# Opening of the even layer: order of the initial loads on the SP queue and of the first projection steps

A Trainium2 kernel in Tile, reviewed for correctness before it was run.

## The reference

~~~python
import math
import jax
import jax.numpy as jnp
from jax import lax
import numpy as np
D_MODEL = 1024
BATCH = 1
SEQ = 256
DEPTH = 2
GRID_W = 64
CTX_LEN = 256
EPS = 1e-6
NEG_INF = -1e30
N_MOD = 6
D_FF = 4 * D_MODEL
ROPE_BASE = 10000.0
HY_WIDTH = D_MODEL // 2
HY_SHORT = 3
HY_EMB = 33
HY_BANDS = (HY_EMB - 1) // 2
HY_HIDDEN = 64
HY_TARGET = 1e-2
HY_FAST_PCT = 0.3
HY_SLOW_PCT = 1.5
HY_MIN_DECAY = -math.log(HY_TARGET) / HY_SLOW_PCT
HY_MAX_DECAY = -math.log(HY_TARGET) / HY_FAST_PCT
ATT_HEADS = 8
ATT_KV_HEADS = 2
ATT_GROUP = ATT_HEADS // ATT_KV_HEADS
HEAD_DIM = 64
ATT_WIDTH = ATT_HEADS * HEAD_DIM
KV_WIDTH = ATT_KV_HEADS * HEAD_DIM
WINDOW = 128
BLOCK = 128
EV_IN = 3 * HY_WIDTH + ATT_WIDTH + 2 * KV_WIDTH
EV_OUT = HY_WIDTH + ATT_WIDTH
RET_HEADS = 4
RET_DK = D_MODEL // RET_HEADS
RET_DV = 2 * RET_DK
RET_CHUNK = 128
RET_QK = RET_HEADS * RET_DK
RET_V = RET_HEADS * RET_DV
OD_IN = 2 * RET_QK + 3 * RET_V
OD_OUT = RET_V
N_EVEN = (DEPTH + 1) // 2
N_ODD = DEPTH // 2
kernel_name = 'hybrid_hyena_swa_retention_dit'
def rms_norm(x, g):
    xf = x.astype(jnp.float32)
    y = xf * lax.rsqrt(jnp.mean(xf * xf, axis=-1, keepdims=True) + EPS)
    return (y * g.astype(jnp.float32)).astype(x.dtype)
def modulate(h, shift, scale):
    return h * (1 + scale) + shift
def sq_relu_mlp(h, w1, w2):
    return jnp.square(jax.nn.relu(h @ w1)) @ w2
def rotate_half(x, cos, sin):
    x1, x2 = jnp.split(x, 2, axis=-1)
    return jnp.concatenate([x1 * cos - x2 * sin, x2 * cos + x1 * sin], axis=-1)
def rope_2d(x, pos_row, pos_col):
    half, quarter = HEAD_DIM // 2, HEAD_DIM // 4
    inv = ROPE_BASE ** (-jnp.arange(quarter, dtype=jnp.float32) / quarter)
    parts = []
    for xa, pos in ((x[..., :half], pos_row), (x[..., half:], pos_col)):
        ang = pos[:, None] * inv[None, :]
        parts.append(rotate_half(xa, jnp.cos(ang)[:, None, :].astype(x.dtype), jnp.sin(ang)[:, None, :].astype(x.dtype)))
    return jnp.concatenate(parts, axis=-1)
def rope_1d(x, pos):
    inv = ROPE_BASE ** (-jnp.linspace(0.0, 1.0, RET_DK // 2, dtype=jnp.float32))
    ang = pos[:, None] * inv[None, :]
    return rotate_half(x, jnp.cos(ang), jnp.sin(ang))
def short_conv(u, w, b):
    L = u.shape[1]
    up = jnp.pad(u, ((0, 0), (1, 1), (0, 0)))
    return up[:, :L] * w[0] + up[:, 1:L + 1] * w[1] + up[:, 2:] * w[2] + b
def hyena_filter_freq(L, w1, b1, w2, b2, w3, freq, decay):
    f32 = jnp.float32
    t = (jnp.arange(L, dtype=f32) / L)[:, None]
    bands = jnp.linspace(1e-4, HY_BANDS - 1, HY_BANDS, dtype=f32)
    ang = 2.0 * math.pi * t * bands[None, :]
    z = jnp.concatenate([t, jnp.cos(ang), -jnp.sin(ang)], axis=-1)
    fr = freq.astype(f32)
    hid = jnp.sin(fr * (z @ w1.astype(f32) + b1.astype(f32)))
    hid = jnp.sin(fr * (hid @ w2.astype(f32) + b2.astype(f32)))
    h = (hid @ w3.astype(f32)).reshape(L, 2, HY_WIDTH)
    h = h * jnp.exp(-t[:, :, None] * jnp.abs(decay.astype(f32))[None])
    h_pos, h_neg = h[:, 0], h[1:, 1]
    norm = jnp.sqrt(jnp.sum(h_pos * h_pos, axis=0) + jnp.sum(h_neg * h_neg, axis=0))
    h_circ = jnp.concatenate([h_pos, jnp.zeros((1, HY_WIDTH), f32), h_neg[::-1]], axis=0) / norm
    return jnp.fft.rfft(h_circ, axis=0)
def hyena(u, conv_w, conv_b, bias, filt):
    L = u.shape[1]
    x0, x1, v = jnp.split(short_conv(u, conv_w, conv_b), 3, axis=-1)
    z = v * x1
    hf = hyena_filter_freq(L, *filt)
    zf = jnp.fft.rfft(z.astype(jnp.float32), n=2 * L, axis=1)
    y = jnp.fft.irfft(zf * hf[None], n=2 * L, axis=1)[:, :L].astype(z.dtype)
    return x0 * (y + z * bias)
def softmax_with_sink(s, sink):
    col = jnp.broadcast_to(sink, s.shape[:-1] + (1,))
    return jax.nn.softmax(jnp.concatenate([s, col], axis=-1), axis=-1)[..., :-1]
def latent_window_attention(q, k, v, k_c, v_c, sink):
    B, S = q.shape[:2]
    nb = S // BLOCK
    n_win = 3 * BLOCK
    scale = HEAD_DIM ** -0.5
    qb = q.reshape(B, nb, BLOCK, ATT_KV_HEADS, ATT_GROUP, HEAD_DIM)
    def band(t):
        tp = jnp.pad(t, ((0, 0), (BLOCK, BLOCK), (0, 0), (0, 0))).reshape(B, nb + 2, BLOCK, ATT_KV_HEADS, HEAD_DIM)
        return jnp.concatenate([tp[:, :-2], tp[:, 1:-1], tp[:, 2:]], axis=2)
    kw, vw = band(k), band(v)
    q_off = jnp.arange(BLOCK)[:, None]
    k_off = jnp.arange(n_win)[None, :] - BLOCK
    key_pos = jnp.arange(nb)[:, None, None] * BLOCK + k_off[None]
    valid = (jnp.abs(q_off - k_off) <= WINDOW)[None] & (key_pos >= 0) & (key_pos < S)
    s_loc = jnp.einsum('bnqkgd,bnskd->bkgnqs', qb, kw).astype(jnp.float32) * scale
    s_loc = jnp.where(valid, s_loc, NEG_INF)
    s_ctx = jnp.einsum('bnqkgd,bckd->bkgnqc', qb, k_c).astype(jnp.float32) * scale
    sink_b = sink.astype(jnp.float32).reshape(1, ATT_KV_HEADS, ATT_GROUP, 1, 1, 1)
    p = softmax_with_sink(jnp.concatenate([s_loc, s_ctx], axis=-1), sink_b).astype(v.dtype)
    o = (jnp.einsum('bkgnqs,bnskd->bnqkgd', p[..., :n_win], vw)
         + jnp.einsum('bkgnqc,bckd->bnqkgd', p[..., n_win:], v_c))
    return o.reshape(B, S, ATT_WIDTH)
def context_attention(q_c, k_c, v_c, sink):
    B, Lc = q_c.shape[:2]
    qg = q_c.reshape(B, Lc, ATT_KV_HEADS, ATT_GROUP, HEAD_DIM)
    s = jnp.einsum('bqkgd,bskd->bkgqs', qg, k_c).astype(jnp.float32) * HEAD_DIM ** -0.5
    p = softmax_with_sink(s, sink.astype(jnp.float32).reshape(1, ATT_KV_HEADS, ATT_GROUP, 1, 1)).astype(v_c.dtype)
    return jnp.einsum('bkgqs,bskd->bqkgd', p, v_c).reshape(B, Lc, ATT_WIDTH)
def even_mixer(h_c, h_l, w_in, w_out, conv_w, conv_b, hy_w1, hy_b1, hy_w2, hy_b2, hy_w3, hy_freq,
               hy_decay, hy_bias, sink, pos_row, pos_col, need_ctx_out):
    filt = (hy_w1, hy_b1, hy_w2, hy_b2, hy_w3, hy_freq, hy_decay)
    i_q = 3 * HY_WIDTH
    i_k = i_q + ATT_WIDTH
    i_v = i_k + KV_WIDTH
    def heads(p):
        B, L, _ = p.shape
        return (p[..., i_q:i_k].reshape(B, L, ATT_HEADS, HEAD_DIM),
                p[..., i_k:i_v].reshape(B, L, ATT_KV_HEADS, HEAD_DIM),
                p[..., i_v:].reshape(B, L, ATT_KV_HEADS, HEAD_DIM))
    p_l = h_l @ w_in
    p_c = h_c @ w_in
    q_l, k_l, v_l = heads(p_l)
    q_c, k_c, v_c = heads(p_c)
    q_l = rope_2d(q_l, pos_row, pos_col)
    k_l = rope_2d(k_l, pos_row, pos_col)
    y_l = jnp.concatenate([hyena(p_l[..., :i_q], conv_w, conv_b, hy_bias, filt),
                           latent_window_attention(q_l, k_l, v_l, k_c, v_c, sink)], axis=-1) @ w_out
    y_c = None
    if need_ctx_out:
        y_c = jnp.concatenate([hyena(p_c[..., :i_q], conv_w, conv_b, hy_bias, filt),
                               context_attention(q_c, k_c, v_c, sink)], axis=-1) @ w_out
    return y_c, y_l
def chunk_retention(q, k, v, state, log_gamma):
    B, H, L, _ = q.shape
    n = L // RET_CHUNK
    idx = jnp.arange(RET_CHUNK, dtype=jnp.float32)
    diff = idx[:, None] - idx[None, :]
    dmask = jnp.exp(jnp.where(diff >= 0, diff[None] * log_gamma[:, None, None], -jnp.inf))
    xi = jnp.exp((idx + 1)[None, :] * log_gamma[:, None])[..., None]
    zeta = jnp.exp((RET_CHUNK - 1 - idx)[None, :] * log_gamma[:, None])[..., None]
    g_chunk = jnp.exp(RET_CHUNK * log_gamma)[:, None, None]
    def to_chunks(t):
        return t.reshape(B, H, n, RET_CHUNK, t.shape[-1]).transpose(2, 0, 1, 3, 4)
    def step(R, inp):
        qn, kn, vn = inp
        inner = jnp.einsum('bhid,bhjd->bhij', qn, kn) * dmask
        o = jnp.einsum('bhij,bhje->bhie', inner, vn) + jnp.einsum('bhid,bhde->bhie', qn * xi, R)
        R = g_chunk * R + jnp.einsum('bhjd,bhje->bhde', kn * zeta, vn)
        return R, o
    state, o = lax.scan(step, state, (to_chunks(q), to_chunks(k), to_chunks(v)))
    return o.transpose(1, 2, 0, 3, 4).reshape(B, H, L, RET_DV), state
def retention_direction(q_c, k_c, v_c, q_l, k_l, v_l, log_gamma):
    B, H, Lc = q_c.shape[:3]
    Ll = q_l.shape[2]
    pos_c = jnp.arange(Lc, dtype=jnp.float32)
    pos_l = Lc + jnp.arange(Ll, dtype=jnp.float32)
    state0 = jnp.zeros((B, H, RET_DK, RET_DV), jnp.float32)
    o_c, state_c = chunk_retention(rope_1d(q_c, pos_c), rope_1d(k_c, pos_c), v_c, state0, log_gamma)
    o_l, _ = chunk_retention(rope_1d(q_l, pos_l), rope_1d(k_l, pos_l), v_l, state_c, log_gamma)
    return o_c, o_l
def head_rms(o):
    o = o * lax.rsqrt(jnp.mean(o * o, axis=-1, keepdims=True) + EPS)
    B, H, L, dv = o.shape
    return o.transpose(0, 2, 1, 3).reshape(B, L, H * dv)
def retention_mixer(h_c, h_l, w_in, w_out, log_rate, need_ctx_out):
    def split(p):
        B, L, _ = p.shape
        f32 = jnp.float32
        q = p[..., :RET_QK].reshape(B, L, RET_HEADS, RET_DK).transpose(0, 2, 1, 3).astype(f32)
        k = p[..., RET_QK:2 * RET_QK].reshape(B, L, RET_HEADS, RET_DK).transpose(0, 2, 1, 3).astype(f32) * RET_DK ** -0.5
        v = p[..., 2 * RET_QK:2 * RET_QK + RET_V].reshape(B, L, RET_HEADS, RET_DV).transpose(0, 2, 1, 3).astype(f32)
        g_f = p[..., 2 * RET_QK + RET_V:2 * RET_QK + 2 * RET_V]
        g_b = p[..., 2 * RET_QK + 2 * RET_V:]
        return q, k, v, g_f, g_b
    q_l, k_l, v_l, gf_l, gb_l = split(h_l @ w_in)
    q_c, k_c, v_c, gf_c, gb_c = split(h_c @ w_in)
    log_gamma = -jnp.exp(log_rate.astype(jnp.float32))
    def flip(t):
        return t[:, :, ::-1]
    of_c, of_l = retention_direction(q_c, k_c, v_c, q_l, k_l, v_l, log_gamma[0])
    ob_c, ob_l = retention_direction(flip(q_c), flip(k_c), flip(v_c), flip(q_l), flip(k_l), flip(v_l), log_gamma[1])
    def merge(o_f, o_b, g_f, g_b):
        y = jax.nn.silu(g_f) * head_rms(o_f).astype(g_f.dtype) + jax.nn.silu(g_b) * head_rms(o_b).astype(g_b.dtype)
        return y @ w_out
    y_l = merge(of_l, flip(ob_l), gf_l, gb_l)
    y_c = None
    if need_ctx_out:
        y_c = merge(of_c, flip(ob_c), gf_c, gb_c)
    return y_c, y_l
def setup_inputs(seed: int = 0) -> dict:
    key = jax.random.key(seed)
    ks = jax.random.split(key, 32)
    D = D_MODEL
    def nrm(k, shape, scale):
        return jax.random.normal(k, shape, jnp.float32) * scale
    hy_base = jnp.linspace(HY_MIN_DECAY, HY_MAX_DECAY, HY_WIDTH, dtype=jnp.float32)
    ret_base = -(5.0 + jnp.arange(RET_HEADS, dtype=jnp.float32)) * math.log(2.0)
    return {
        'x': nrm(ks[0], (BATCH, SEQ, D), 1.0),
        'c': nrm(ks[1], (BATCH, D), 1.0),
        'ctx': nrm(ks[2], (BATCH, CTX_LEN, D), 1.0),
        'c_ctx': nrm(ks[3], (D,), 1.0),
        'ada_w': nrm(ks[4], (DEPTH, D, N_MOD * D), 0.5 * D ** -0.5),
        'ada_b': nrm(ks[5], (DEPTH, N_MOD * D), 0.01),
        'norm_mix_g': 1.0 + nrm(ks[6], (DEPTH, D), 0.02),
        'norm_mlp_g': 1.0 + nrm(ks[7], (DEPTH, D), 0.02),
        'mlp_w1': nrm(ks[8], (DEPTH, D, D_FF), D ** -0.5),
        'mlp_w2': nrm(ks[9], (DEPTH, D_FF, D), D_FF ** -0.5),
        'ev_w_in': nrm(ks[10], (N_EVEN, D, EV_IN), D ** -0.5),
        'ev_w_out': nrm(ks[11], (N_EVEN, EV_OUT, D), EV_OUT ** -0.5),
        'hy_conv_w': nrm(ks[12], (N_EVEN, HY_SHORT, 3 * HY_WIDTH), HY_SHORT ** -0.5),
        'hy_conv_b': nrm(ks[13], (N_EVEN, 3 * HY_WIDTH), 0.02),
        'hy_w1': nrm(ks[14], (N_EVEN, HY_EMB, HY_HIDDEN), HY_EMB ** -0.5),
        'hy_b1': nrm(ks[15], (N_EVEN, HY_HIDDEN), 0.1),
        'hy_w2': nrm(ks[16], (N_EVEN, HY_HIDDEN, HY_HIDDEN), HY_HIDDEN ** -0.5),
        'hy_b2': nrm(ks[17], (N_EVEN, HY_HIDDEN), 0.1),
        'hy_w3': nrm(ks[18], (N_EVEN, HY_HIDDEN, 2 * HY_WIDTH), HY_HIDDEN ** -0.5),
        'hy_freq': 1.0 + nrm(ks[19], (N_EVEN, HY_HIDDEN), 0.1),
        'hy_decay': hy_base * (1.0 + nrm(ks[20], (N_EVEN, 2, HY_WIDTH), 0.05)),
        'hy_bias': nrm(ks[21], (N_EVEN, HY_WIDTH), 1.0),
        'attn_sink': nrm(ks[22], (N_EVEN, ATT_HEADS), 0.5),
        'od_w_in': nrm(ks[23], (N_ODD, D, OD_IN), D ** -0.5),
        'od_w_out': nrm(ks[24], (N_ODD, OD_OUT, D), OD_OUT ** -0.5),
        'ret_log_rate': ret_base + nrm(ks[25], (N_ODD, 2, RET_HEADS), 0.05),
        'final_g': 1.0 + nrm(ks[26], (D,), 0.02),
    }
def reference(x, c, ctx, c_ctx, ada_w, ada_b, norm_mix_g, norm_mlp_g, mlp_w1, mlp_w2,
              ev_w_in, ev_w_out, hy_conv_w, hy_conv_b, hy_w1, hy_b1, hy_w2, hy_b2, hy_w3, hy_freq,
              hy_decay, hy_bias, attn_sink, od_w_in, od_w_out, ret_log_rate, final_g):
    n_tok = x.shape[1]
    rows = n_tok // GRID_W
    grid_r, grid_c = jnp.meshgrid(jnp.arange(rows, dtype=jnp.float32),
                                  jnp.arange(GRID_W, dtype=jnp.float32), indexing='ij')
    pos_row = grid_r.reshape(-1)
    pos_col = grid_c.reshape(-1)
    c_act = jax.nn.silu(c)
    cc_act = jax.nn.silu(c_ctx)
    for i in range(DEPTH):
        need_ctx_out = i < DEPTH - 1
        mod_l = (c_act @ ada_w[i] + ada_b[i])[:, None, :]
        mod_c = cc_act @ ada_w[i] + ada_b[i]
        sh_a, sc_a, g_a, sh_m, sc_m, g_m = jnp.split(mod_l, N_MOD, axis=-1)
        csh_a, csc_a, cg_a, csh_m, csc_m, cg_m = jnp.split(mod_c, N_MOD, axis=-1)
        h_l = modulate(rms_norm(x, norm_mix_g[i]), sh_a, sc_a)
        h_c = modulate(rms_norm(ctx, norm_mix_g[i]), csh_a, csc_a)
        j = i // 2
        if i % 2 == 0:
            y_c, y_l = even_mixer(h_c, h_l, ev_w_in[j], ev_w_out[j], hy_conv_w[j], hy_conv_b[j],
                                  hy_w1[j], hy_b1[j], hy_w2[j], hy_b2[j], hy_w3[j], hy_freq[j],
                                  hy_decay[j], hy_bias[j], attn_sink[j], pos_row, pos_col, need_ctx_out)
        else:
            y_c, y_l = retention_mixer(h_c, h_l, od_w_in[j], od_w_out[j], ret_log_rate[j], need_ctx_out)
        x = x + g_a * y_l
        x = x + g_m * sq_relu_mlp(modulate(rms_norm(x, norm_mlp_g[i]), sh_m, sc_m), mlp_w1[i], mlp_w2[i])
        if need_ctx_out:
            ctx = ctx + cg_a * y_c
            ctx = ctx + cg_m * sq_relu_mlp(modulate(rms_norm(ctx, norm_mlp_g[i]), csh_m, csc_m), mlp_w1[i], mlp_w2[i])
    return rms_norm(x, final_g)
_drawn_inputs = setup_inputs
def setup_inputs(seed=0):
    import zlib
    import numpy as np
    out = dict(_drawn_inputs(seed))
    spreads = {}
    factors = {'norm_mix_g': 3.505,
     'norm_mlp_g': 15.06,
     'hy_conv_b': 4.22,
     'attn_sink': 8.0,
     'final_g': 21.186,
     'od_w_in': 4.47,
     'od_w_out': 4.481,
     'ret_log_rate': 8.0}
    for name, (base, spread) in spreads.items():
        noise = np.random.default_rng([zlib.crc32(name.encode()), seed]).standard_normal(out[name].shape)
        drawn = base * np.exp(spread * noise) if base else spread * noise
        out[name] = jnp.asarray(drawn.astype(out[name].dtype))
    for name, factor in factors.items():
        out[name] = (out[name] * factor).astype(out[name].dtype)
    return out
~~~

## The kernel before

This version passed the check below.

Parts that the change does not touch are left out, as marked.

~~~python
import math
from contextlib import nullcontext
import numpy as np
import concourse.bass as bass
import concourse.tile as tile
from concourse import mybir
F32 = mybir.dt.float32
F32R = mybir.dt.float32r
BF16 = mybir.dt.bfloat16
AF = mybir.ActivationFunctionType
ALU = mybir.AluOpType
AX = mybir.AxisListType
P = 128
D = 1024
KT = 8
SEQ = 256
TOK = 512
D_FF = 4096
EPS = 1e-6
GRID_W = 64
HY = 512
NFREQ = 256
NEG = -1e30
TWO_PI = 2.0 * math.pi
MAGIC = 1.5 * 2.0**23
RET_HEADS = 4
MLP1_TAGS = ((("qh", "ql"), ("kh0", "kl0")), (("kh1", "kl1"), ("vh", "vl")))
PRIO = 400
NORM_PRIO = 700
START_PRIO = 2000
T2_MLP, T2_EVEN, T2_ODD = 8, 8, 6
EVEN_MORE = 1
ORDER = (0, 4, 1, 5, 2, 3)
SLOT0 = (2, 2, 2)
SLOTS = ((1, 1, 1, 1, 0, 2), (1, 1, 1, 1, 1, 1), (1, 1, 1, 1, 1, 1), (1, 1, 1, 2, 1, 1))
SPREAD2 = 2
SH_A, SC_A, G_A, SH_M, SC_M, G_M = range(6)
PAR = {}
# ... lines 39 to 46 left out
N_PAR = _n
CST = {}
# ... lines 49 to 52 left out
N_CST = _n
# ... lines 54 to 102 left out
class Build:
    def __init__(self, tc, I, out, dbg=None):
# ... lines 105 to 107 left out
        self.queue, self.los = [], []
        self.engines = {mybir.EngineType.PE, mybir.EngineType.Activation, mybir.EngineType.DVE}
        self.n_units = len(unit_list())
        self.unit_made = 0
# ... lines 112 to 125 left out
    def psm(self):
        return self.ps.tile([P, 512], F32, tag="m", name="psm", bufs=3)
    def psa(self):
        return self.ps.tile([P, 512], F32, tag="a", name="psa", bufs=3)
    def four(self):
        return [self.psm(), self.psm(), self.psm(), self.psa()]
    def psd(self):
        return self.ps.tile([P, 512], F32, tag="d", name="psd", bufs=1)
    def psn(self):
        return self.ps.tile([P, 512], F32, tag="n", name="psn", bufs=1)
    def t2(self, n=512):
        return self.tmp2.tile([P, n], F32, tag="t2", name="t2", bufs=self.n_t2)
    def nq(self):
        return self.tmp.tile([P, 512], F32, tag="nq", name="nq", bufs=4)
    def raw(self, src):
        t = self.wp.tile([P, 1024], F32, tag="raw", name="raw", bufs=5)
# ... lines 142 to 147 left out
    def make_unit(self, src=None):
        with self.tc.high_priority(PRIO):
            src = src or self.unit_raw()
            hi = self.wp.tile([P, 1024], F32R, tag="wh", name="wh", bufs=3)
            lo = self.wp.tile([P, 1024], F32R, tag="wl", name="wl", bufs=3)
# ... lines 153 to 167 left out
    def ada_out(self, layer, ps, n, runs):
        sb = self.tmp.tile([P, n], F32, tag="ad", name="ad", bufs=1)
        self.S.copy(sb, ps[:, 0:n])
        yield 1
        nb = n // P
        ps2 = ps
        for b in range(nb):
            self.PE.transpose(ps2[:, P * b : P * b + P], sb[:, P * b : P * b + P], self.ident)
        src = ps2[:, 0:n].rearrange("p (b j x) -> p j b x", b=nb, j=4)
        for vec, kt, nk, f in runs:
# ... lines 178 to 196 left out
    def first_copy(self, ps):
        sb = self.tmp.tile([P, P], F32, tag="ad", name="ad", bufs=1)
        self.S.copy(sb, ps[:, 0:P])
        return sb
    def first_turn(self, ps, sb):
        self.mm(ps[:, 0:4], sb, self.cst[:, CST["sel"][0] : CST["sel"][1]], True, True)
    def first_mod(self, ps, kt):
        m = self.mod[0][:, SH_A : SC_A + 1, kt]
        p0 = PAR["ada_b0"][0]
# ... lines 206 to 222 left out
    def ada_rows(self, layer, vec, n):
        for kt in range(KT):
            src = self.raw(self.I["adat"][layer, vec, kt])
            for i in range(n):
                junk = self.tmp2.tile([P, 1024], F32, tag="ac", name="ac", bufs=2)
# ... lines 228 to 292 left out
    def inv_sqrt(self, x, n, count, eps=EPS):
        V = self.V
        v, r, a = (self.small.tile([P, 4], F32, tag=f"nw{i}", name="nw")[:, :n] for i in range(3))
# ... lines 296 to 321 left out
    def norm_late(self, layer, sh, sc, h, part):
# ... lines 323 to 337 left out
        with self.tc.manual_schedule(engines={mybir.EngineType.PE}):
# ... lines 339 to 346 left out
            self.rms = self.tmp2.tile([P, SEQ + 2], F32, tag="diff", name="rms", bufs=1)
            with self.tc.high_priority(NORM_PRIO):
                self.S.copy(self.rms, ps[:, : SEQ + 2])
    def norm_proj(self, layer, sh, sc, h, part):
# ... lines 351 to 353 left out
        def mod(g, *kts, flush=False):
            with prio():
                self.modulated(layer, sh, sc, both if g is lat else other, h, kts, g, self.nq if flush else self.t2)
                if flush:
                    self.lows()
        with self.tc.manual_schedule(engines=self.engines):
            mod(lat, 0, 1, flush=True)
            late()
# ... lines 362 to 390 left out
    def split(self, pool, tag, src, n):
        hi = pool.tile([P, n], F32R, tag=tag, name="hi")
        lo = pool.tile([P, n], F32R, tag=tag, name="lo")
# ... lines 394 to 432 left out
    def tail(self, h, T, layer, vec, ms):
# ... lines 434 to 438 left out
        prio = lambda: self.tc.high_priority(NORM_PRIO)
        with self.tc.manual_schedule(engines=self.engines):
            self.proj_a(h, T, pss[0], us[0], lat)
            with prio():
# ... lines 443 to 459 left out
    def mlp(self, layer, T, spread=0, pool=None):
        tc = self.tc
        with nullcontext(pool) if pool else tc.tile_pool(name="mlp", bufs=1, reuse_waits="tile") as pool:
            if layer == 0:
                self.tmp2, self.n_t2 = pool, T2_MLP
                self.cond = pool.tile([P, 2, 1024], F32, tag="cond", name="cond")
                self.nc.sync.dma_start(self.cond, self.I["ccrow"])
            TW = T if layer == 0 else T + 2
# ... lines 468 to 480 left out
            def evac(g, m, ps):
                if m == 0:
                    tags = [("hh", "hl")] * 2 if layer == 0 else MLP1_TAGS[g % 2]
                    hid[g] = [[pool.tile([P, 4 * T], F32R, tag=x, name="hid", bufs=1 if layer else 4) for x in pair] for pair in tags]
# ... lines 485 to 530 left out
    def h_tiles(self, pool, T):
        h = []
        self.h_whole = []
        for i in range(2):
            hh = pool.tile([P, 4 * T], F32R, tag=f"hx{i}", name="hx")
            hl = pool.tile([P, 4 * T], F32R, tag=f"hy{i}", name="hy")
# ... lines 537 to 539 left out
    def sine(self, o, ps, par):
        V = self.V
# ... lines 542 to 559 left out
    def start_loads(self, pool):
        nc, I = self.nc, self.I
        self.hp = pool.tile([P, 256], F32, tag="c2", name="hyp")
# ... lines 563 to 566 left out
        def ada0(kt, tiles):
            parts = []
            for i, t in enumerate(tiles):
                n = t.shape[-1]
                c, o = divmod(i * n, 1024)
                self.last_load = nc.sync.dma_start(t, I["ada0"][kt, c, :, o : o + n]).ins
                parts += [t[:, 512 * j : 512 * j + 512] for j in range(n // 512)]
            self.first_in[kt] = parts[:2], parts[2:]
        def raw(n):
            return [self.wp.tile([P, 1024], F32, tag="raw", name="raw", bufs=5) for _ in range(n)]
        def unit(halves=False):
            t = raw(1)[0]
            for x in range(2 if halves else 1):
                g = slice(512 * x, 512 * x + 512) if halves else slice(0, 1024)
                nc.sync.dma_start(t[:, g], I["w"][self.unit_made, :, g])
                if x == 0 and halves:
                    yield
            self.unit_made += 1
            self.first_w.append(t)
            yield
        whole = lambda *tags: [pool.tile([P, 1024], F32, tag=x, name="ada0") for x in tags]
        ada0(0, raw(2))
        u = unit(True)
        next(u)
        ada0(1, raw(2))
        next(u)
        ada0(2, whole("hr", "hi"))
        next(unit())
        x0 = pool.tile([P, 2, 1024], F32, tag="x0", name="ada0")
        ada0(3, [x0[:, 0], x0[:, 1]])
        self.row = pool.tile([P, 1536], F32, tag="pt", name="row")
        ada0(4, whole("pt", "pt"))
        next(unit())
        self.w3 = pool.tile([P, 1024], F32, tag="pt", name="w3")
        nc.sync.dma_start(self.row, I["hyrow"])
        nc.sync.dma_start(self.w3, I["w3"])
        self.hid = pool.tile([P, 256], F32, tag="c2", name="hid")
        for kt in (5, 6):
            ada0(kt, [pool.tile([P, 512], F32, tag="c2", name="ada0") for _ in range(4)])
            if kt == 5:
                next(unit())
        ada0(7, raw(2))
    def start(self, pool, h):
        tc, nc, V, S, G = self.tc, self.nc, self.V, self.S, self.G
        hp, hid, w3, row = self.hp, self.hid, self.w3, self.row
        lat, ctx = slice(0, SEQ), slice(SEQ, TOK)
        everything = slice(0, TOK)
        engines = {mybir.EngineType.PE, mybir.EngineType.Activation, mybir.EngineType.DVE}
        b1, b2, fr = (self.par[:, PAR["hy"][0] + i : PAR["hy"][0] + i + 1] for i in range(3))
        t0 = CST["tneg"][0]
        dexp = pool.tile([P, 2, 2, 512], F32, tag="zt", name="dexp")
        ht = self.ht = pool.tile([P, 2, 2, 512], F32, tag="zt", name="ht")
        half = [slice(64 * t, 64 * t + 64) for t in range(2)]
        ws = {}
        def steps(g, n=99):
            for _ in range(n):
                next(g, 0)
        with tc.manual_schedule(engines=engines):
            sq = {}
            def square(kt):
                sq[kt] = self.t2()
                S.activation(sq[kt], self.res[:, kt], AF.Square)
            def add(a, b):
                self.tt(sq[a], sq[a], sq.pop(b), ALU.add)
            def table(f):
                S.activation(self.small.tile([P, 4], F32, tag="pre", name="pre")[:, 0:1], self.eps, f)
            def weights_hi(kt):
                j, x = kt // 2, kt % 2
                if x == 0:
                    ws[j] = [self.wp.tile([P, 1024], F32R, tag=t, name=n, bufs=3) for t, n in (("wh", "hi"), ("wl", "lo"))]
                c = slice(512 * x, 512 * x + 512)
                S.copy(ws[j][0][:, c], self.first_w[j][:, c])
            def weights_lo(kt):
                j, x = kt // 2, kt % 2
                c = slice(512 * x, 512 * x + 512)
                self.lo(ws[j][1][:, c], self.first_w[j][:, c], ws[j][0][:, c])
            def layer(lhs, rhs):
                ps = self.psm()
                for t in range(2):
                    self.PE.matmul(ps[half[t], :P], lhsT=lhs[half[t]], rhs=rhs[half[t]], start=True, stop=True, tile_position=(64 * t, 64 * t))
                return ps
            table(AF.Silu)
            pm = layer(hp[:, 0:64], hp[:, 64:192])
            sine = self.sine(hid[:, 0:P], pm[:, :P], (fr, b1))
            steps(sine)
            c0 = PAR["cc"][0]
            S.activation(self.csil[:, :, 0:2], self.par[:, c0 : c0 + 16].rearrange("p (k i) -> p k i", i=2), AF.Silu)
            square(0)
            pm = layer(hp[:, 192:256], hid[:, 0:P])
            square(1)
            add(0, 1)
            sine = self.sine(hid[:, P : 2 * P], pm[:, :P], (fr, b2))
            steps(sine, 6)
            square(2)
            square(3)
            steps(sine)
            add(2, 3)
            square(4)
            add(0, 2)
            square(5)
            add(4, 5)
            square(6)
            add(0, 4)
            square(7)
            table(AF.Sqrt)
            sums = self.rstd_sums([sq[6], sq[0], sq[7]], everything, self.psa())
            ps = self.first_mm(0)
            rs = self.inv_sqrt(sums, 4, D)
            sb = self.first_copy(ps)
            weights_hi(0)
            psr = self.psn()
            dg = self.t2()
            for t, g in enumerate((lat, ctx)):
                self.diagonal(rs[:, 2 * t : 2 * t + 2], 2, dg[:, g])
                if t == 0:
                    self.first_turn(ps, sb)
                self.mm(psr[:, g], self.ones, dg[:, g], True, True)
            self.first_mod(ps, 0)
            def begin(kt, g=None):
                self.modulated(0, SH_A, SC_A, psr, h, (kt,), everything, self.nq)
            begin(0)
            weights_lo(0)
            self.lows()
            ps = self.first_mm(1)
            sb = self.first_copy(ps)
            self.first_turn(ps, sb)
            self.first_mod(ps, 1)
            weights_hi(1)
            weights_lo(1)
            table(AF.Exp)
            pss = self.four()
            def product(kt, a, b):
                w, x = ws[kt // 2], h[kt]
                for m in range(4):
                    c = (kt % 2) * 512 + m * P
                    self.mm(pss[m], w[a][:, c : c + P], x[b], kt == 0 and a == 0 and b == 0, kt == 7 and b == 1)
            def hts(i):
                psh = [self.psa(), self.psa()]
                for t in range(2):
                    self.PE.matmul(psh[t], lhsT=hid[half[t], P : 2 * P], rhs=w3[half[t], 512 * i : 512 * i + 512], start=True, stop=True, tile_position=(64 * t, 0))
                for t in range(2):
                    self.tt(ht[:, t, i], psh[t], dexp[:, t, i], ALU.mult)
            acc = None
            for kt in range(8):
                if kt < 7:
                    begin(kt + 1)
                    self.lows()
                product(kt, 0, 0)
                product(kt, 1, 0)
                if kt < 6:
                    ps = self.first_mm(kt + 2)
                    sb = self.first_copy(ps)
                    weights_hi(kt + 2)
                    weights_lo(kt + 2)
                product(kt, 0, 1)
                if kt < 6:
                    self.first_turn(ps, sb)
                    self.first_mod(ps, kt + 2)
                if kt == 3:
                    S.activation(row[:, 0:1024], row[:, 0:1024], AF.Abs)
                if kt in (4, 5):
                    t = kt - 4
                    for i in range(2):
                        S.activation(dexp[:, t, i], row[:, 512 * i : 512 * i + 512], AF.Exp, scale=self.cst[:, t0 + t : t0 + t + 1])
                if kt in (5, 6):
                    i = kt - 5
                    hts(i)
                    if i:
                        G.memset(ht[0:1, 0, 1, :], 0.0)
                    for t in range(2):
                        x = self.t2()
                        S.activation(x, ht[:, t, i], AF.Square)
                        if acc is None:
                            acc = x
                        else:
                            self.tt(acc, acc, x, ALU.add)
            self.ht_sums = acc
        return pss
    def filter_norm(self, pool):
        nc, V, S, G = self.nc, self.V, self.S, self.G
        ht = self.ht
        rs = self.inv_sqrt(self.rstd_sums([self.ht_sums], slice(0, 512), self.psd()), 4, 1, 0.0)
        yield 1
        rn = self.nq()
        psr = self.psd()
        self.across(rs, 4, psr, self.t2())
        S.copy(rn, psr)
        yield 1
        eo = pool.tile([P, 2, 2, 512], F32, tag="zt", name="eo")
        self.tt(eo[:, 0], ht[:, :, 0], ht[:, :, 1], ALU.add)
        self.tt(eo[:, 1], ht[:, :, 0], ht[:, :, 1], ALU.subtract)
        self.eo, self.rn, self.hybias = eo, rn, self.row[:, 1024:]
    def filter(self, pool):
        nc, V, S = self.nc, self.V, self.S
        eo, rn, bias = self.eo, self.rn, self.hybias
        dft = self.dft_raw
        w0 = CST["wf"][0]
        self.hr = pool.tile([P, 2, 512], F32, tag="hr", name="hr")
        self.hi = pool.tile([P, 2, 512], F32, tag="hi", name="hi")
        self.hn = pool.tile([P, 512], F32, tag="hn", name="hn")
        def spec(o, tab, which, ft, real):
            ps = self.psm()
            for t in range(2):
                self.mm(ps, dft[:, tab, t, ft * 128 : ft * 128 + 128], eo[:, which, t], t == 0, t == 1)
            a = self.t2()
            self.tt(a, ps, rn, ALU.mult)
            if real:
                self.tt(a, a, bias, ALU.add)
            S.activation(o, a, AF.Copy, scale=self.cst[:, w0 + ft : w0 + ft + 1])
        for ft in range(2):
            spec(self.hr[:, ft], 0, 0, ft, True)
            spec(self.hi[:, ft], 1, 1, ft, False)
            if ft == 0:
                yield 1
        V.memset(self.hi[0:1, 0, :], 0.0)
        spec(self.hn, 1, 0, 0, True)
        t = self.t2()
        S.copy(t[0:1, :], self.hn[0:1, :])
        S.copy(self.hn, self.hr[:, 0])
        S.copy(self.hn[0:1, :], t[0:1, :])
        yield 1
    def conv(self, ps, idx, u=None):
        w0, b0 = PAR["conv_w"][0], PAR["conv_b"][0]
        w = [self.par[:, w0 + 12 * j + idx : w0 + 12 * j + idx + 1] for j in range(3)]
        u = self.t2() if u is None else u
        self.S.activation(u, ps, AF.Identity, scale=w[1], bias=self.par[:, b0 + idx : b0 + idx + 1])
        pv = ps.rearrange("p (g t) -> p g t", g=2)
        uv = u.rearrange("p (g t) -> p g t", g=2)
        self.V.scalar_tensor_tensor(uv[:, :, 1:], pv[:, :, :-1], w[0], uv[:, :, 1:], op0=ALU.mult, op1=ALU.add)
        self.V.scalar_tensor_tensor(uv[:, :, :-1], pv[:, :, 1:], w[2], uv[:, :, :-1], op0=ALU.mult, op1=ALU.add)
        return u
    def rope2d(self, ps, pool):
        return self.rope2d_of(self.rope2d_in(ps), pool)
    def rope2d_in(self, ps):
        x = self.t2()
        self.S.copy(x, ps)
        return x
    def rope2d_of(self, x, pool):
        sw = self.t2()
        lat = x[:, :SEQ]
        self.V.stream_shuffle(sw[:, :SEQ], lat, mask=[(i + 16) % 32 for i in range(32)])
        self.tt(sw[:, :SEQ], sw[:, :SEQ], self.rope[:, 1], ALU.mult)
        self.tt(lat, lat, self.rope[:, 0], ALU.mult)
        self.tt(lat, lat, sw[:, :SEQ], ALU.add)
        return self.split(pool, "c2", x, 512)
    def even(self):
        tc, nc, V, S, G, I = self.tc, self.nc, self.V, self.S, self.G, self.I
        with tc.tile_pool(name="even", bufs=1, reuse_waits="tile") as pool0:
            class Sized:
                bufs = {"c2": 10, "zt": 2, "x0": 1, "y": 4, "pt": 4}
                def tile(self, shape, dt, tag, name):
                    return pool0.tile(shape, dt, tag=tag, name=name, bufs=self.bufs.get(tag, 1))
            pool = Sized()
            self.tmp2, self.n_t2 = pool0, T2_EVEN
            self.rope = pool.tile([P, 2, SEQ], F32, tag="rope", name="rope")
            self.mask = pool.tile([P, 2, P], BF16, tag="mask", name="mask")
            self.identb = pool.tile([P, P], BF16, tag="identb", name="identb")
            hy = [pool.tile([P, 2048], F32R, tag="y", name="hy") for _ in range(4)]
            cols = lambda kt: slice((kt % 4) * 512, (kt % 4) * 512 + 512)
            h = [(hy[2 * (kt // 4)][:, cols(kt)], hy[2 * (kt // 4) + 1][:, cols(kt)]) for kt in range(8)]
            everything = slice(0, TOK)
            self.start_loads(pool)
            pss = self.start(pool, h)
            self.first_prio.close()
            with tc.issue_after(self.last_load):
                self.dft_raw = pool.tile([P, 2, 2, 256], F32, tag="x0", name="dftraw")
                nc.sync.dma_start(self.dft_raw, I["dft"])
                nc.sync.dma_start(self.rope, I["rope2"])
                mask_f = self.t2(256)
                nc.sync.dma_start(mask_f, I["mask2"])
            V.tensor_copy(self.mask, mask_f.rearrange("p (a b) -> p a b", a=2))
            V.tensor_copy(self.identb, self.ident)
            pk, pv, pq0, pq1 = pss
            q = [None] * 4
            self.qs = q
            zt, x1, x0, cat = [], {}, None, [None] * 8
            Y, tabs, pss = {}, [], []
            table = lambda n: [x[:, P * n : P * n + P] for x in tabs]
            vz = pool.tile([P, 4, P], F32, tag="v", name="v")
            later = []
            def turn(i, z):
                if not zt:
                    zt.extend(pool.tile([P, 4, 512], F32R, tag="zt", name="zt") for _ in range(2))
                pz = self.psm()
                for t in range(4):
                    self.PE.transpose(pz[:, t * P : t * P + P], z[:, t * P : t * P + P], self.ident)
                pz3 = pz.rearrange("p (t c) -> p t c", t=4)
                cs = slice(P * i, P * i + P)
                S.copy(zt[0][:, :, cs], pz3)
                self.lo(zt[1][:, :, cs], pz3, zt[0][:, :, cs])
            def item(n):
                nonlocal x0
                ps, u = self.psm(), self.unit()
                self.proj_a(h, TOK, ps, u, kts=range(4))
                yield
                self.proj_a(h, TOK, ps, u, kts=range(4, 8))
                before, later[:] = later[:], []
                if n < 10:
                    i = (n - 2) // 2
                    c = self.conv(ps, (8 if n % 2 else 4) + i, self.nq())
                    if n % 2 == 0:
                        x1[i] = c
                    else:
                        self.tt(c, x1.pop(i), c, ALU.mult)
                        pm = self.nq()
                        c3, pm3 = c.rearrange("p (g t) -> p g t", g=2), pm.rearrange("p (g x t) -> p g x t", g=2, x=2)
                        for j, op in enumerate((ALU.add, ALU.subtract)):
                            self.tt(pm3[:, :, j], c3[:, :, :P], c3[:, :, : P - 1 : -1], op)
                        later.append(lambda: turn(i, pm))
                else:
                    if x0 is None:
                        x0 = pool.tile([P, 4, 512], F32, tag="x0", name="x0")
                    self.conv(ps, n - 10, x0[:, n - 10])
                for f in before:
                    f()
                self.more(EVEN_MORE + n % 2)
                yield
            self.adas = [self.ada(0, G_A, SH_M), self.ada(0, SC_M)]
            with tc.manual_schedule(engines={mybir.EngineType.PE}):
                with tc.issue_after(self.last_act):
                    k = self.rope2d(pk, pool)
                    vsb = self.t2()
                    S.copy(vsb, pv)
                    q[0] = self.rope2d(pq0, pool)
                    q1 = self.rope2d_in(pq1)
                    norm = self.filter_norm(pool)
                    p2 = self.proj_a(h, TOK, self.psn())
                    next(norm)
                    p3 = self.proj_a(h, TOK)
                    next(norm)
                    pvt = self.psm()
                    for t in range(4):
                        self.PE.transpose(pvt[:, t * P : t * P + P], vsb[:, t * P : t * P + P], self.ident)
                    pvt3 = pvt.rearrange("p (t c) -> p t c", t=4)
                    S.copy(vz, pvt3)
                    next(norm, 0)
                heads = [self.attention(pool, t, k, vz, cat) for t in range(4)]
                q[1] = self.rope2d_of(q1, pool)
                def halves():
                    for n in range(2, 14):
                        yield from item(n)
                        if n == 2:
                            yield from self.filter(pool)
                def spectrum(g, ft):
                    if ft == 0:
                        Y[g] = [pool.tile([P, 2, 2, 512], F32R, tag="y", name="y") for _ in range(2)]
                    zz = []
                    for tab in range(2):
                        ps = self.psa()
                        n = 2 * g + (ft + tab) % 2
                        self.mm3(ps, table(2 * ft + tab), (zt[0][:, n], zt[1][:, n]), True, True)
                        zz.append(ps)
                    zr, zi = zz
                    hr, hi = self.hr[:, ft], self.hi[:, ft]
                    hr2 = hr if ft else self.hn
                    for ri, (a1, b1, a2, b2, op) in enumerate(((zr, hr, zi, hi, ALU.subtract), (zr, hi, zi, hr2, ALU.add))):
                        a, b = self.nq(), self.nq()
                        self.tt(a, a1, b1, ALU.mult)
                        self.tt(b, a2, b2, ALU.mult)
                        self.tt(a, a, b, op, G)
                        S.copy(Y[g][0][:, ft, ri], a)
                        self.lo(Y[g][1][:, ft, ri], a, Y[g][0][:, ft, ri])
                def spectra():
                    raw = self.raw(I["dft2"])
                    tabs.extend(pool.tile([P, 1024], F32R, tag="pt", name="dft") for _ in range(2))
                    S.copy(tabs[0], raw)
                    self.lo(tabs[1], raw, tabs[0])
                    self.all_adas()
                    pss.extend([self.psm(), self.psm(), self.psm(), self.psd()])
                    u = None
                    for x in ORDER:
                        if x < 4:
                            spectrum(x // 2, x % 2)
                        else:
                            u = u or self.unit()
                            self.proj_k(cat, pss, (x,), x == 4, False, u, x - 4)
                        yield
                def fills():
                    yield from halves()
                    yield from spectra()
                fill = fills()
                def slot(n=1):
                    for _ in range(n):
                        next(fill, 0)
                for x in range(3):
                    heads[0][0][x]()
                    slot(SLOT0[x])
# ... lines 954 to 965 left out
            S.activation(self.small.tile([P, 4], F32, tag="pre", name="pre"), self.last_sm, AF.Sqrt)
            y = {}
            def back(g):
                ab = [self.psa(), self.psa()]
                for x, ps in enumerate(ab):
                    for ft in range(2):
                        ri = (x + ft) % 2
                        self.mm3(ps, table(4 + 2 * ft + ri), (Y[g][0][:, ft, ri], Y[g][1][:, ft, ri]), ft == 0, ft == 1)
                y[g], b = [self.t2(), self.t2()], self.t2()
                S.copy(b, ab[1])
# ... lines 976 to 980 left out
            ch = pool.tile([P, 4, 512], F32R, tag="zt", name="ch")
            cl = pool.tile([P, 4, 512], F32R, tag="zt", name="cl")
# ... lines 983 to 1006 left out
    def attention(self, pool, t, k, vz, cat):
        V, S = self.V, self.S
        half = [slice(64 * u, 64 * u + 64) for u in range(2)]
        e = [[], []]
        st = [[self.small.tile([P, 4], F32, tag=f"at{i}", name="at", bufs=4) for i in range(4)] for _ in range(2)]
# ... lines 1012 to 1029 left out
        def softmax(x, u, ps):
# ... lines 1031 to 1041 left out
            for c in range(2 if x == 2 else 1):
                cs = slice(c * SEQ, c * SEQ + SEQ) if x == 2 else slice(0, 512)
                S.activation(p[:, cs], ps[:, cs], AF.Exp, bias=nm[:, x + c : x + c + 1], scale=0.125, accum_out=sm[:, x + c : x + c + 1])
            e[u].append(p)
            if x == 2:
                S.activation(es, nm, AF.Exp, bias=sink, scale=1.0)
                self.tt(sm, sm, es, ALU.add)
                V.reciprocal(sm, sm)
# ... lines 1050 to 1054 left out
        def turn(x):
            if not turned:
                turned.extend(pool.tile([P, 6, SEQ], F32, tag="pt", name="pt") for _ in range(2))
# ... lines 1058 to 1083 left out
    def odd(self, stop=False):
        tc, nc, V, S, G, I = self.tc, self.nc, self.V, self.S, self.G, self.I
        with tc.tile_pool(name="odd", bufs=1, reuse_waits="tile") as pool:
            self.tmp2, self.n_t2 = pool, T2_ODD
            h = self.h_tiles(pool, TOK)
            rope = pool.tile([P, 6, SEQ], F32, tag="rope", name="rope1")
            nc.sync.dma_start(rope, I["rope1"])
            diff = pool.tile([P, 2, 512], F32, tag="diff", name="diff")
            nc.sync.dma_start(diff, I["diff"])
            tri = pool.tile([P, 2, P], F32, tag="tri", name="tri")
            nc.sync.dma_start(tri, I["tri"])
            lg = pool.tile([P, 8], F32, tag="lg", name="lg")
# ... lines 1096 to 1098 left out
            with self.tc.issue_after(self.last_act):
                S.activation(lg, self.par[:, r0 : r0 + 8], AF.Exp)
            V.tensor_scalar(lg, lg, -1.0, None, op0=ALU.mult)
            def rot(dst, x, c, s, sign):
                pc = self.t2().rearrange("p (a b) -> p a b", a=2)
                pn = self.t2().rearrange("p (a b) -> p a b", a=2)
                cb = rope[:, c].unsqueeze(1).to_broadcast([P, 2, SEQ])
                sb = rope[:, s].unsqueeze(1).to_broadcast([P, 2, SEQ])
                self.tt(pc, x, cb, ALU.mult)
                self.tt(pn, x, sb, ALU.mult)
                for d, sg in zip(dst, sign):
                    a, b = (ALU.subtract, ALU.add) if sg > 0 else (ALU.add, ALU.subtract)
                    self.tt(d[:, 0], pc[:, 0], pn[:, 1], a)
                    self.tt(d[:, 1], pc[:, 1], pn[:, 0], b)
            def heads_qk(hd):
# ... lines 1114 to 1121 left out
                qh = pool.tile([P, 2, 2, SEQ], F32R, tag="qh", name="qh")
                ql = pool.tile([P, 2, 2, SEQ], F32R, tag="ql", name="ql")
                k = [
                    (pool.tile([P, 2, TOK], F32R, tag=f"kh{d}", name="kh"), pool.tile([P, 2, TOK], F32R, tag=f"kl{d}", name="kl"))
# ... lines 1126 to 1144 left out
            def values():
# ... lines 1146 to 1154 left out
                vh = pool.tile([P, 4, 512], F32R, tag="vh", name="vh")
                vl = pool.tile([P, 4, 512], F32R, tag="vl", name="vl")
# ... lines 1157 to 1160 left out
            def scores(hd, q, k):
                out = []
                for d in range(2):
                    E = self.t2()
                    S.activation(E, diff[:, d], AF.Exp, scale=lg[:, 4 * d + hd : 4 * d + hd + 1])
                    ms = slice(0, P) if d == 0 else slice(384, 512)
                    self.tt(E[:, ms], E[:, ms], tri[:, d], ALU.mult)
# ... lines 1168 to 1172 left out
                    sh = pool.tile([P, 896], F32R, tag=f"sh{d}", name="sh")
                    sl = pool.tile([P, 896], F32R, tag=f"sl{d}", name="sl")
# ... lines 1175 to 1189 left out
            def gates():
                sg = pool.tile([P, 2, 2, 512], F32, tag="sg", name="sg")
# ... lines 1192 to 1208 left out
            def outs(s, v, sg):
                for t in range(2):
                    ss = self.small.tile([P, 4], F32, tag="ss", name="ss")[:, :2]
# ... lines 1212 to 1224 left out
            def yt(sg):
                yh = pool.tile([P, 4, SEQ], F32R, tag="yh", name="yth", bufs=2)
                yl = pool.tile([P, 4, SEQ], F32R, tag="yl", name="ytl", bufs=2)
# ... lines 1228 to 1261 left out
            self.all_adas()
            with tc.manual_schedule(engines={mybir.EngineType.PE}):
                od_out(y[2], range(3))
                last = yt(sg)
# ... lines 1266 to 1286 left out
    def run(self, stop=None):
        tc, nc, V, S, G, I = self.tc, self.nc, self.V, self.S, self.G, self.I
        from contextlib import ExitStack
        with ExitStack() as es:
            self.keep = es.enter_context(tc.tile_pool(name="keep", bufs=1))
            self.small = es.enter_context(tc.tile_pool(name="small", bufs=2))
            self.tmp = es.enter_context(tc.tile_pool(name="tmp", bufs=1))
            self.wp = es.enter_context(tc.tile_pool(name="wp", bufs=3))
            self.ps = es.enter_context(tc.tile_pool(name="ps", bufs=4, space=bass.MemoryType.PSUM))
# ... lines 1296 to 1298 left out
            self.par = keep.tile([P, N_PAR], F32, tag="par", name="par")
            self.cst = keep.tile([P, N_CST], F32, tag="cst", name="cst")
            self.res = keep.tile([P, KT, TOK], F32, tag="res", name="res")
# ... lines 1302 to 1305 left out
            self.ones = keep.tile([P, P], F32, tag="ones", name="ones")
            V.memset(self.ones, 1.0)
            self.eps = keep.tile([P, 1], F32, tag="eps", name="eps")
            V.memset(self.eps, EPS)
            self.csil = keep.tile([P, KT, 32], F32, tag="csil", name="csil")
            V.memset(self.csil, 0.0)
            self.nsink = keep.tile([P, 8], F32, tag="nsink", name="nsink")
            s0 = PAR["sink"][0]
            V.tensor_scalar(self.nsink, self.par[:, s0 : s0 + 8], -1.0, None, op0=ALU.mult)
            self.mod = [keep.tile([P, 6, KT, 2], F32, tag=f"mod{i}", name="mod") for i in range(2)]
# ... lines 1316 to 1327 left out
    def final(self, hs):
# ... lines 1329 to 1332 left out
        sums = self.psd()
        def product(m):
            ps = self.proj_a(hs, SEQ)
            with self.tc.high_priority(NORM_PRIO):
# ... lines 1337 to 1345 left out
        def turn(m):
            for t in range(2):
                c = (m % 4) * P
                self.PE.transpose(banks[t][m // 4][:, c : c + P], scaled[m][:, t * P : t * P + P], self.ident)
        with self.tc.manual_schedule(engines={mybir.EngineType.PE}):
            for m in range(6):
                product(m)
                scale(m)
                if m > 1:
                    turn(m - 2)
            acc = self.sums(SEQ, 6)
            product(6)
            scale(6)
            turn(4)
            product(7)
            turn(5)
            with self.tc.high_priority(NORM_PRIO):
# ... lines 1363 to 1367 left out
        with self.tc.high_priority(NORM_PRIO):
            rs = self.inv_sqrt(sums, 2, D)
            for t in range(2):
                y = self.wp.tile([P, 1024], F32, tag="raw", name="y", bufs=5)
# ... lines 1372 to 1429 left out
def arrange(a):
# ... lines 1431 to 1438 left out
    f["ccrow"] = np.tile(np.stack([a["c"][0], a["c_ctx"]])[None], (P, 1, 1))
# ... lines 1440 to 1452 left out
    put("sink", np.tile(a["attn_sink"], (P, 1)))
    put("rate", np.tile(a["ret_log_rate"][0].reshape(1, 8), (P, 1)))
    par[:, PAR["hy"][0] : PAR["hy"][1]] = np.tile(np.stack([a["hy_b1"][0], a["hy_b2"][0], a["hy_freq"][0]], 1), (2, 1))
# ... lines 1456 to 1462 left out
    f["w3"] = np.tile(a["hy_w3"][0], (2, 1))
    f["hyrow"] = np.tile(np.concatenate([a["hy_decay"][0].reshape(-1), a["hy_bias"][0].reshape(-1)])[None], (P, 1))
# ... lines 1465 to 1485 left out
def kernel(**inputs):
# ... lines 1487 to 1490 left out
    I = {
        n: nc.dram_tensor(f"in_{n}", v.shape, mybir.dt.from_np(v.dtype), kind="ExternalInput").ap()
        for n, v in arrays.items()
    }
    out = nc.dram_tensor("out", (2, P, D), F32, kind="ExternalOutput").ap()
# ... lines 1496 to 1500 left out
~~~

## The change

The change aims to start the first projection earlier. The high-part product of k-tile 0 now goes ahead of the turn, modulation and low-part weight work for k-tile 1, and the Exp table is loaded only when the filter decay needs it. The initial loads are placed under a manual schedule for SP, so that they leave in the order in which `start_loads` writes them and the data needed first arrives first.

~~~diff
--- before.py
+++ after.py
@@ -688,13 +688,9 @@
             weights_lo(0)
             self.lows()
             ps = self.first_mm(1)
             sb = self.first_copy(ps)
-            self.first_turn(ps, sb)
-            self.first_mod(ps, 1)
             weights_hi(1)
-            weights_lo(1)
-            table(AF.Exp)
             pss = self.four()
             def product(kt, a, b):
                 w, x = ws[kt // 2], h[kt]
                 for m in range(4):
@@ -707,12 +703,18 @@
                 for t in range(2):
                     self.tt(ht[:, t, i], psh[t], dexp[:, t, i], ALU.mult)
             acc = None
             for kt in range(8):
+                if kt == 0:
+                    product(kt, 0, 0)
+                    self.first_turn(ps, sb)
+                    self.first_mod(ps, 1)
+                    weights_lo(1)
                 if kt < 7:
                     begin(kt + 1)
                     self.lows()
-                product(kt, 0, 0)
+                if kt:
+                    product(kt, 0, 0)
                 product(kt, 1, 0)
                 if kt < 6:
                     ps = self.first_mm(kt + 2)
                     sb = self.first_copy(ps)
@@ -722,8 +724,9 @@
                 if kt < 6:
                     self.first_turn(ps, sb)
                     self.first_mod(ps, kt + 2)
                 if kt == 3:
+                    table(AF.Exp)
                     S.activation(row[:, 0:1024], row[:, 0:1024], AF.Abs)
                 if kt in (4, 5):
                     t = kt - 4
                     for i in range(2):
@@ -824,9 +827,10 @@
             hy = [pool.tile([P, 2048], F32R, tag="y", name="hy") for _ in range(4)]
             cols = lambda kt: slice((kt % 4) * 512, (kt % 4) * 512 + 512)
             h = [(hy[2 * (kt // 4)][:, cols(kt)], hy[2 * (kt // 4) + 1][:, cols(kt)]) for kt in range(8)]
             everything = slice(0, TOK)
-            self.start_loads(pool)
+            with tc.manual_schedule(engines={mybir.EngineType.SP}):
+                self.start_loads(pool)
             pss = self.start(pool, h)
             self.first_prio.close()
             with tc.issue_after(self.last_load):
                 self.dft_raw = pool.tile([P, 2, 2, 256], F32, tag="x0", name="dftraw")
~~~

## The check

The check is the build for the chip, then a run in the instruction-level simulator with its race detector on. The run must end, and the outputs must be finite and agree with the reference within bounds. The ways it can end:

A. it passes
B. a data race: two accesses to the same memory (SBUF, PSUM or DRAM) that nothing orders, a PSUM bank conflict among them
C. a semaphore race: a wait that different increments can meet, or an increment or clear that is not ordered with a wait and can change what the wait sees
D. deadlock or hang: instructions wait on each other for ever, whether the build finds the cycle, the simulator stops, or the run times out
E. NaN or inf turns up in an output or on the way
F. wrong values: finite, but they differ from the reference by more than the check allows
G. a read of memory that was never written or still holds another tile's data, or an access out of bounds
H. the build refuses the kernel: no space, an operand or instruction that the hardware rules do not allow, or a check of the builder such as low-precision accumulation
I. the chip stops the program with an error

## The review, before the run

**Arithmetic order in `start`.** For `kt == 0` the order is now `product(0,0,0)`, `first_turn(ps, sb)`, `first_mod(ps, 1)`, `weights_lo(1)`, `begin(1)`, `self.lows()`, `product(0,1,0)`.
- `product(0,0,0)` reads the high weights of half 0 and the high part of `h[0]`. `weights_hi(0)` and `begin(0)` write both earlier.
- `product(0,1,0)` reads the low weights from `weights_lo(0)`. `begin(1)` still follows `first_mod(ps, 1)`.
- The start and stop flags keep the same first and last matmul for each bank. No value changes.

**PSUM.** `ps` of `first_mm(1)` now lives across the first write of `pss`.
- `four()` takes all three "m" banks and one of three "a" banks.
- The body of `first_mm` is not shown. The old loop already called it with `pss` open, so it cannot need a fourth "m" bank.
- If it uses "a", one for `four` plus one is two of three. The start flag in `first_turn` falls in another bank, so it clears no bits of the open groups (the Trainium skill's PSUM page: a bank's zero region is that bank only).

**Small tiles.** "ad" has one buffer. `first_turn` for k-tile 1 precedes the copy for k-tile 2, so this is safe. "pre" has two buffers, written on ACT without readers. Moving `table(AF.Exp)` affects only when a table set is loaded.

**SP order against slots.** This is the place that deserves the least trust. The "raw" tag has five buffers.
- `ada0(0, raw(2))`, `unit(True)` and `ada0(1, raw(2))` fill all five.
- The next `next(unit())`, just after `ada0(2, whole("hr", "hi"))`, needs a sixth. It must wait until an earlier raw tile is released.
- The earliest release is of the `ada0(0)` tiles, after `first_mm(0)`. The unit's tile waits for `weights_lo(1)`, and the `ada0(1)` tiles wait for `first_mm(1)`.

Before the change, loads with free slots could pass this blocked one. Under `manual_schedule(engines={mybir.EngineType.SP})` everything behind it in `start_loads` waits: `x0`, the "pt" loads, two more units, the eight "c2" tiles of `for kt in (5, 6)`, and `ada0(7, raw(2))`.

Now consider "c2", with 10 buffers: `hp`, `hid` and eight ada tiles. The space is exactly enough, but a tile takes its place at its first write, and tiles of one tag are first written in code order.
- `self.hid = pool.tile(...)` stands ahead of the eight loads, but that line writes nothing.
- The first write of `hid` is the sine in `start`, after all of `start_loads`. In first-write order `hid` is therefore the tenth "c2" tile, behind the eight loads.

PE is also in manual order: `layer(hp[:, 0:64], ...)`, then `layer(hp[:, 192:256], hid[:, 0:P])`, then the sums, then `first_mm(0)`. That closes a loop:
1. The sixth raw load waits for `first_mm(0)` to release a slot.
2. `first_mm(0)` waits on PE behind the second `layer`, which reads `hid`.
3. `hid` waits for its turn in "c2", behind the ada loads of k-tiles 5 and 6.
4. Those loads wait on SP behind the sixth raw load.

The old code had no link 4, since the "c2" loads had free slots and could issue at once. The one doubt is whether the tag order still binds while slots are free. If it does not, `hid` takes a free slot and the chain opens.

**Other tags in the load block.** "pt" holds two ada tiles, `row` and `w3`, four of four. "x0", "hr" and "hi" are each first used here. None is first written by compute that `first_mm(0)` needs. Apart from `hid`, the later raw loads r7 to r10 are freed by `first_mm(0)`, `first_mm(1)` and `weights_lo(1)`, whose inputs were loaded earlier in SP order.

**Races, NaN, bounds.** All tiles remain tracked, no access pattern changes and no manual semaphore is added.

Chances: A 0.24, B 0.01, C 0.005, D 0.67, E 0.01, F 0.02, G 0.02, H 0.02, I 0.005.

Forecast: D.

## The result

The version deadlocked.

~~~text
DeadlockException: Deadlock detected!
Tile raw_120 (needed by I-121, InstDMACopy from kernel.py::581) is waiting for a slot of tag 'raw' (without tag= or offset=, a tile's tag is its name) of pool 'wp' (bufs=5); all of that tag's slots are held by raw_105, raw_106, raw_109, raw_111, raw_112.
If the tiles on a line above must be live at the same time, raise bufs= for their tag or give some of them another tag.
  line 1500, in kernel: with tile.TileContext(nc, schedule_with_timeline_sim=True) as tc:
~~~

## The repair

A later version passed the same check. Against the failing version:

~~~diff
--- before.py
+++ after.py
@@ -585,43 +585,47 @@
             self.first_w.append(t)
             yield
         whole = lambda *tags: [pool.tile([P, 1024], F32, tag=x, name="ada0") for x in tags]
         ada0(0, raw(2))
         u = unit(True)
         next(u)
         ada0(1, raw(2))
         next(u)
         ada0(2, whole("hr", "hi"))
+        self.hid = pool.tile([P, 256], F32, tag="c2", name="hid")
+        yield
         next(unit())
         x0 = pool.tile([P, 2, 1024], F32, tag="x0", name="ada0")
         ada0(3, [x0[:, 0], x0[:, 1]])
         self.row = pool.tile([P, 1536], F32, tag="pt", name="row")
         ada0(4, whole("pt", "pt"))
         next(unit())
         self.w3 = pool.tile([P, 1024], F32, tag="pt", name="w3")
         nc.sync.dma_start(self.row, I["hyrow"])
         nc.sync.dma_start(self.w3, I["w3"])
-        self.hid = pool.tile([P, 256], F32, tag="c2", name="hid")
         for kt in (5, 6):
             ada0(kt, [pool.tile([P, 512], F32, tag="c2", name="ada0") for _ in range(4)])
-            if kt == 5:
-                next(unit())
+        yield
+        next(unit())
         ada0(7, raw(2))
-    def start(self, pool, h):
+        yield
+    def start(self, pool, h, loads):
         tc, nc, V, S, G = self.tc, self.nc, self.V, self.S, self.G
-        hp, hid, w3, row = self.hp, self.hid, self.w3, self.row
+        next(loads)
+        hp = self.hp
         lat, ctx = slice(0, SEQ), slice(SEQ, TOK)
         everything = slice(0, TOK)
-        engines = {mybir.EngineType.PE, mybir.EngineType.Activation, mybir.EngineType.DVE}
+        engines = {mybir.EngineType.PE, mybir.EngineType.Activation, mybir.EngineType.DVE, mybir.EngineType.SP}
         b1, b2, fr = (self.par[:, PAR["hy"][0] + i : PAR["hy"][0] + i + 1] for i in range(3))
         t0 = CST["tneg"][0]
         dexp = pool.tile([P, 2, 2, 512], F32, tag="zt", name="dexp")
         ht = self.ht = pool.tile([P, 2, 2, 512], F32, tag="zt", name="ht")
+        hid = self.hid
         half = [slice(64 * t, 64 * t + 64) for t in range(2)]
         ws = {}
         def steps(g, n=99):
             for _ in range(n):
                 next(g, 0)
         with tc.manual_schedule(engines=engines):
             sq = {}
             def square(kt):
                 sq[kt] = self.t2()
@@ -665,18 +669,20 @@
             add(0, 2)
             square(5)
             add(4, 5)
             square(6)
             add(0, 4)
             square(7)
             table(AF.Sqrt)
             sums = self.rstd_sums([sq[6], sq[0], sq[7]], everything, self.psa())
             ps = self.first_mm(0)
+            next(loads)
+            w3, row = self.w3, self.row
             rs = self.inv_sqrt(sums, 4, D)
             sb = self.first_copy(ps)
             weights_hi(0)
             psr = self.psn()
             dg = self.t2()
             for t, g in enumerate((lat, ctx)):
                 self.diagonal(rs[:, 2 * t : 2 * t + 2], 2, dg[:, g])
                 if t == 0:
                     self.first_turn(ps, sb)
@@ -703,18 +709,19 @@
                 for t in range(2):
                     self.tt(ht[:, t, i], psh[t], dexp[:, t, i], ALU.mult)
             acc = None
             for kt in range(8):
                 if kt == 0:
                     product(kt, 0, 0)
                     self.first_turn(ps, sb)
                     self.first_mod(ps, 1)
                     weights_lo(1)
+                    next(loads)
                 if kt < 7:
                     begin(kt + 1)
                     self.lows()
                 if kt:
                     product(kt, 0, 0)
                 product(kt, 1, 0)
                 if kt < 6:
                     ps = self.first_mm(kt + 2)
                     sb = self.first_copy(ps)
@@ -822,21 +829,20 @@
             pool = Sized()
             self.tmp2, self.n_t2 = pool0, T2_EVEN
             self.rope = pool.tile([P, 2, SEQ], F32, tag="rope", name="rope")
             self.mask = pool.tile([P, 2, P], BF16, tag="mask", name="mask")
             self.identb = pool.tile([P, P], BF16, tag="identb", name="identb")
             hy = [pool.tile([P, 2048], F32R, tag="y", name="hy") for _ in range(4)]
             cols = lambda kt: slice((kt % 4) * 512, (kt % 4) * 512 + 512)
             h = [(hy[2 * (kt // 4)][:, cols(kt)], hy[2 * (kt // 4) + 1][:, cols(kt)]) for kt in range(8)]
             everything = slice(0, TOK)
-            with tc.manual_schedule(engines={mybir.EngineType.SP}):
-                self.start_loads(pool)
-            pss = self.start(pool, h)
+            loads = self.start_loads(pool)
+            pss = self.start(pool, h, loads)
             self.first_prio.close()
             with tc.issue_after(self.last_load):
                 self.dft_raw = pool.tile([P, 2, 2, 256], F32, tag="x0", name="dftraw")
                 nc.sync.dma_start(self.dft_raw, I["dft"])
                 nc.sync.dma_start(self.rope, I["rope2"])
                 mask_f = self.t2(256)
                 nc.sync.dma_start(mask_f, I["mask2"])
             V.tensor_copy(self.mask, mask_f.rearrange("p (a b) -> p a b", a=2))
             V.tensor_copy(self.identb, self.ident)
~~~

## Which parts matter

Each of these was run through the same check:

- only the part of the repair at lines 619 to 619 (from `half = [slice(64 * t, 64 * t + 64) for t in range(2)]`) of the failing version: deadlocked, as before
- the repair without its part at lines 712 to 712 (from `if kt < 7:`) of the failing version: was refused by the build ("IndexError: list index out of range /   line 1326, in run: self.even() /   line 838, in even: pss = self.start(pool, h, loads)")

## Why

The deciding lines are `with tc.manual_schedule(engines={mybir.EngineType.SP}):` around `self.start_loads(pool)`. They hold the loads on SP to code order, and that order contains a load that cannot go until compute has run.

**The waiter.** Counting the numbers the message uses, one per tile and per DMA from raw_105:
- `ada0(0, raw(2))` makes raw_105 and raw_106, and two DMAs follow.
- The first `next(u)` makes raw_109.
- `ada0(1, raw(2))` makes raw_111 and raw_112.
- Two DMAs, the unit's second half, two "hr"/"hi" tiles and their DMAs bring the count to 119.

So raw_120 and I-121 are the `next(unit())` after `ada0(2, whole("hr", "hi"))`. Line 581 is the DMA inside `unit`. This is the sixth "raw" tile for `bufs=5`, and the five holders named are exactly the first five.

**The holders.** In code order I-121 stands in `start_loads`, ahead of everything in `start`. All the releasing readers stand later, in `start`: `first_mm(0)` for raw_105 and raw_106, `first_mm(1)` for raw_111 and raw_112, and `weights_lo(1)` as the last reader of raw_109. I-121 therefore waits for code written after it. That alone is no cycle, because PE, ACT and DVE have their own streams.

**The closing link.**
- PE is in manual order too, so `first_mm(0)` follows `layer(hp[:, 192:256], hid[:, 0:P])`, which reads `hid`.
- `hid` has tag "c2" and is first written by the sine in `start`.
- The eight "c2" loads of `for kt in (5, 6)` are written earlier in the code. Tiles of one tag are first written in code order, so `hid` waits for those loads even though ten slots suffice.
- Those loads now sit on SP behind I-121.

Before the change SP could issue the "c2" loads past the blocked one.

**The repair.** It turns `start_loads` into three stages resumed by `next(loads)`.
- Stage one ends before the sixth raw load and is written before the manual block.
- Stage two is written after `first_mm(0)`. It needs two raw slots, and `first_mm(0)` frees two.
- The "c2" loads are in stage two, so `hid` is now written ahead of them.
- Stage three follows `weights_lo(1)`. It needs three slots, and raw_109, raw_111 and raw_112 are free by then. Moving the unit out of `if kt == 5` keeps this count.

Every blocked load now stands after its releaser in the code. This cures the cycle. SP stays in manual order for stages two and three.

**What the runs decide.** The part at line 619, which binds `hid` again, deadlocks as before when applied alone, so it is not enough by itself; by the code it binds a name and moves no load. The early `self.hid` and the late `w3, row = self.w3, self.row` look like plumbing too. Without the resume at line 712 the build fails with `IndexError: list index out of range`. That agrees with `first_w` holding three units when `weights_hi(6)` asks for index 3; the run says nothing about the deadlock. The moved `product(kt, 0, 0)` and `table(AF.Exp)` remain in the passing version, so they do not deadlock by themselves.

**What stays open.** The message names neither `hid` nor "c2", and the bodies of `sine`, `first_mm` and `rstd_sums` are left out. Another tile loaded behind I-121 could close the same loop. No run moves only the "c2" loads behind the sine, or only drops the SP manual block; the latter would be the smallest undoing (not run).

## On a chip

The build stops at the cycle, so no program reaches a chip. If every link were emitted as a wait, the first-write order of "c2" included, SP and PE would wait on each other and the kernel would hang. That "c2" link is a rule by which slots are handed out, not a data dependence, so a program without it need not hang. This is inferred from the code and from the Trainium skill's page on debugging hangs, which lists an unsatisfiable set of dependencies as a cause; it was not run.

## The review in hindsight

The review was right in the letter and in the waiter. The deciding step was to count the "raw" tiles in `start_loads` against five slots and find that the load after `ada0(2, whole("hr", "hi"))` "needs a sixth". It then asked what the releasing `first_mm(0)` needs in turn. The tool's message names that load and the first five tiles as holders.

The second deciding step was to look at first writes rather than at `tile()` calls: `self.hid = pool.tile(...)` stands ahead of the "c2" loads but "writes nothing". Going by the `tile()` calls, the loop would have seemed open.

The doubt it left, "whether the tag order still binds while slots are free", is not settled directly by the message, which does not mention "c2". The repair, which writes the "c2" loads after the sine, fits the review's chain. No real flaw shows.

## What to carry to other kernels

When a queue of loads is pinned to code order, count each tag's tiles against its slots and find the first load that must wait for a release. Then list every load pinned behind it and check that nothing the releasing instruction needs is among them, including tiles that merely come later in the first-write order of a shared tag. A load order that worked only because later loads could pass a blocked one has to be reworked before it is pinned, for example with each blocked load placed after the compute that frees its slot.
